# A change to a kernel

A Trainium2 kernel in raw Bass. Each change is traced through the code before it is run; then its result is given, and at the end why.

## The inputs

From the reference program:

~~~python
D_MODEL = 2048
BATCH = 1
SEQ = 512
DEPTH = 1
HEAD_DIM = 128
N_FOX_HEADS = 8
N_NSA_HEADS = 8
N_NSA_KV_HEADS = 2
NSA_GROUP = N_NSA_HEADS // N_NSA_KV_HEADS
FOX_WIDTH = N_FOX_HEADS * HEAD_DIM
NSA_WIDTH = N_NSA_HEADS * HEAD_DIM
NSA_KV_WIDTH = N_NSA_KV_HEADS * HEAD_DIM
MIX_WIDTH = FOX_WIDTH + NSA_WIDTH
N_BRANCH = 3
CMP_BLOCK = 32
CMP_STRIDE = 16
SEL_BLOCK = 64
N_SEL = 8
WINDOW = 512
Q_BLOCK = 128
N_BUCKETS = 32
MAX_DISTANCE = 128
D_FF = -(-(8 * D_MODEL) // (3 * 256)) * 256
N_MOD = 6
IN_SPLITS = (FOX_WIDTH, FOX_WIDTH, FOX_WIDTH, N_FOX_HEADS, NSA_WIDTH,
             N_BRANCH * NSA_KV_WIDTH, N_BRANCH * NSA_KV_WIDTH, N_BRANCH * N_NSA_HEADS)
IN_WIDTH = 3 * FOX_WIDTH + N_FOX_HEADS + NSA_WIDTH + 2 * N_BRANCH * NSA_KV_WIDTH + N_BRANCH * N_NSA_HEADS
SCALE = HEAD_DIM ** -0.5
EPS = 1e-6
NEG = -1e30
FORCE = 1e6
kernel_name = 'hymba_fox_nsa_adaln_block'
_drawn_inputs = setup_inputs
def setup_inputs(seed: int = 0) -> dict:
    key = jax.random.key(seed)
    ks = jax.random.split(key, 20)
    nrm = lambda k, shape, sc: jax.random.normal(k, shape, jnp.float32) * sc
    gain = lambda k, shape: 1.0 + 0.02 * jax.random.normal(k, shape, jnp.float32)
    return {
        'x': nrm(ks[0], (BATCH, SEQ, D_MODEL), 1.0),
        'c': nrm(ks[1], (BATCH, D_MODEL), 1.0),
        'ada_w': nrm(ks[2], (DEPTH, D_MODEL, N_MOD * D_MODEL), 0.02),
        'ada_b': nrm(ks[3], (DEPTH, N_MOD * D_MODEL), 0.02),
        'norm1_gain': gain(ks[4], (DEPTH, D_MODEL)),
        'norm2_gain': gain(ks[5], (DEPTH, D_MODEL)),
        'w_in': nrm(ks[6], (DEPTH, D_MODEL, IN_WIDTH), D_MODEL ** -0.5),
        'fox_f_bias': jax.random.uniform(ks[7], (DEPTH, N_FOX_HEADS), jnp.float32, 1.0, 4.0),
        'fox_q_gain': gain(ks[8], (DEPTH, HEAD_DIM)),
        'fox_k_gain': gain(ks[9], (DEPTH, HEAD_DIM)),
        'nsa_q_gain': gain(ks[10], (DEPTH, HEAD_DIM)),
        'nsa_k_gain': gain(ks[11], (DEPTH, N_BRANCH, HEAD_DIM)),
        'nsa_cmp_pos': nrm(ks[12], (DEPTH, 2, CMP_BLOCK, HEAD_DIM), 0.1),
        'nsa_cmp_w1': nrm(ks[13], (DEPTH, 2, CMP_BLOCK * HEAD_DIM, HEAD_DIM), (CMP_BLOCK * HEAD_DIM) ** -0.5),
        'nsa_cmp_w2': nrm(ks[14], (DEPTH, 2, HEAD_DIM, HEAD_DIM), HEAD_DIM ** -0.5),
        'rel_bias': nrm(ks[15], (N_BUCKETS, N_NSA_HEADS), 0.1),
        'mix_out_gain': gain(ks[16], (DEPTH, MIX_WIDTH)),
        'w_out': nrm(ks[17], (DEPTH, MIX_WIDTH, D_MODEL), MIX_WIDTH ** -0.5),
        'ffn_w_gate': nrm(ks[18], (DEPTH, D_MODEL, D_FF), D_MODEL ** -0.5),
        'ffn_w_up': nrm(jax.random.fold_in(ks[18], 1), (DEPTH, D_MODEL, D_FF), D_MODEL ** -0.5),
        'ffn_w_down': nrm(ks[19], (DEPTH, D_FF, D_MODEL), D_FF ** -0.5),
    }
def setup_inputs(seed=0):
    import zlib
    import numpy as np
    out = dict(_drawn_inputs(seed))
    spreads = {}
    factors = {'norm1_gain': 7.249,
     'norm2_gain': 4.745,
     'fox_q_gain': 8.0,
     'fox_k_gain': 8.0,
     'nsa_q_gain': 8.0,
     'nsa_k_gain': 8.0,
     'rel_bias': 6.188,
     'mix_out_gain': 5.473}
    for name, (base, spread) in spreads.items():
        noise = np.random.default_rng([zlib.crc32(name.encode()), seed]).standard_normal(out[name].shape)
        drawn = base * np.exp(spread * noise) if base else spread * noise
        out[name] = jnp.asarray(drawn.astype(out[name].dtype))
    for name, factor in factors.items():
        out[name] = (out[name] * factor).astype(out[name].dtype)
    return out
~~~

## The kernel

This version passes the check below. Parts that the changes do not touch are left out, as marked.

~~~python
from contextlib import ExitStack
import numpy as np
import concourse.bass as bass
from concourse import mybir
F32 = mybir.dt.float32
F32R = mybir.dt.float32r
BF16 = mybir.dt.bfloat16
ALU = mybir.AluOpType
ACT = mybir.ActivationFunctionType
AX = mybir.AxisListType
P = 128
S = 512
ST = S // P
D = 2048
KT = D // P
NH = 8
DFF = 5632
NBUCKET, MAXDIST = 32, 128
CB, CS = 32, 16
NCMP = (S - CB) // CS + 1
SCALE = P ** -0.5
EPS = 1e-6
NEG = -1e30
# ... lines 24 to 28 left out
CW = 512
NSTAGE, NW = 4, 2
GCH = KT // CK
# ... lines 32 to 38 stand in the diff
S_AT = {3: (0, 0), 2: (1, 0), 1: (2, 0), 0: (2, 256)}
T_AT = {0: (3, 0), 1: (4, 0), 3: (4, 384), 2: (5, 0)}
T_SB = {0: 0, 1: 512, 3: 896, 2: 1024}
P_SB = {3: 0, 2: 512, 1: 896, 0: 1152}
ACW = 256
ADA_STEPS = 128
# ... lines 45 to 56 left out
def hybrid_layer(nc, A, out):
    with ExitStack() as ctx:
        base = (nc.sbuf_base + 63) // 64 * 64
        RH, RQ = base, base + 65536
        RW = RQ + 57344
        RX = RW + 32768
        RM = RX + 32768
        def at(name, shape, dt, offset):
            return nc.alloc_sbuf_tensor_at(name, shape, dt, offset=offset)
        def sem(name):
            return ctx.enter_context(nc.semaphore(name))
# ... lines 68 to 71 left out
        sq_first = at("sq_first", [P, D], F32, RH + 32768)
        rel = at("rel", [P, NH, S], F32, RH + 16384)
        probc = at("probc", [P, 2, ST, 4, NCMP + 1], F32, RH + 49152)
        probcT = at("probcT", [P, 2, S], F32, RH + 53248)
        vcz = at("vcz", [P, 2, 4, P], F32, RH + 57344)
        cmp_bias = at("cmp_bias", [P, NH, CBW], F32, RH + 61440)
# ... lines 78 to 84 stand in the diff
        partial = at("partial", [P, S], F32, RQ + 12288)
        wsmall_hi = at("wsmall_hi", [P, KT, NSMALL], F32R, RQ + 49152)
# ... lines 87 to 95 left out
        nv = at("nv", [P, ST, CW], F32, RQ + 49152)
# ... lines 97 to 123 left out
        acc = at("acc", [P, 2, D], F32, RM)
        m = RM + 16384
        def small(name, shape, dt=F32):
            nonlocal m
            size = 2 if dt == BF16 else 4
            for n in shape[1:]:
                size *= n
            t = at(name, shape, dt, m)
            m += (size + 31) // 32 * 32
            return t
        par = small("par", [P, NPAR])
        adab = small("adab", [P, 96])
        mod = small("mod", [P, 6, KT])
# ... lines 137 to 142 left out
        ones = ones_r[:, :].bitcast(F32)
        identb = small("identb", [P, P], BF16)
        maskb = small("maskb", [P, P], BF16)
        eps = small("eps", [P, 1])
        ssx = small("ssx", [P, ST])
        rx = small("rx", [P, ST])
        nmax = small("nmax", [P, ST])
# ... lines 150 to 155 stand in the diff
        ssf = small("ssf", [P, S])
        assert m <= nc.sbuf_usable_end, m - nc.sbuf_usable_end
        parn = at("parn", [NPAR, P], F32, RM)
        adabn = at("adabn", [96, P], F32, RM + 512)
        cposn = at("cposn", [2 * CB, P], F32, RM + 1024)
# ... lines 161 to 167 stand in the diff
        hid2 = at("hid2", [P, 2, 2 * NCMP], F32, RX + 30720)
        PS = ctx.enter_context(nc.psum_tensor("PS", [P, 8, S], F32))
# ... lines 170 to 176 stand in the diff
        first_in = [sem(f"ada_first_in{b}") for b in range(4)]
        par_t, par_done, act_s, dve_s = sem("par_t"), sem("par_done"), sem("act_self"), sem("dve_self")
# ... lines 179 to 185 stand in the diff
        h_full, h_hi, h_lo = sem("h_full"), sem("h_hi"), sem("h_lo")
        ws_hi, ws_lo, small_pe = sem("ws_hi"), sem("ws_lo"), sem("small_pe")
# ... lines 188 to 193 left out
        bank_free = [sem(f"bank_free{b}") for b in range(8)]
# ... lines 195 to 197 left out
        ada_acc = sem("ada_acc")
# ... lines 199 to 205 left out
            sem(n) for n in ("unfolded", "hid_pe", "hid_exp", "hid_done", "kcv_pe",
                             "kc_copied", "kc_squared", "kc_ss", "kc_r", "kc_ready", "vc_ready"))
# ... lines 208 to 214 stand in the diff
        xT_in = [sem(f"xT_in{i}") for i in range(4)]
        x1_sq, x1_acc = sem("x1_sq"), sem("x1_acc")
        ssh_pe, rh_done, h2_t, h2_hi, h2_lo = sem("ssh_pe"), sem("rh_done"), sem("h2_t"), sem("h2_hi"), sem("h2_lo")
# ... lines 218 to 263 left out
        UF = NH
# ... lines 265 to 278 left out
        def _(sp):
# ... lines 280 to 289 left out
            sp.dma_start(relb[0:NBUCKET, :], A["rel_bias"]).then_inc(lines_in, 16)
            sp.dma_start(onehot[:, :], A["bucket_onehot"]).then_inc(lines_in, 16)
# ... lines 292 to 295 left out
            for j in range(GCH):
                for s in range(4):
                    if j >= 1:
                        sp.wait_ge(first_acc, KT * (j - 1) + 4 * (s + 1))
                    for comp in range(2):
                        c0 = D * comp + ACW * j
                        sp.dma_start(ada_first[s][:, :, comp, :], ada_p[:, 4 * s:4 * s + 4, c0:c0 + ACW]
                                     ).then_inc(first_in[s], 16)
                    if s == 1:
                        for g in range(2):
                            c = 2 * j + g
                            free_stage(c)
                            c0 = group_cols(g)[0][0]
# ... lines 309 to 317 stand in the diff
                comp, k, half = 2 + a // 32, a % 32 // 2, a % 2
                c0 = D * comp + 1024 * half
                sp.dma_start(ada_ring[:, a % 3, :], ada_t[k, :, c0:c0 + 1024]).then_inc(ada_in[a % 3], 16)
            def project_in(g):
                for j in range(GCH):
                    c = GCH * g + j
                    free_stage(c)
                    if g == 6 and j == NSTAGE:
                        sp.wait_ge(pv_done, UF)
# ... lines 327 to 329 left out
                    if len(pieces) == 2:
                        for (c0, n), n0, landed in zip(pieces, (0, 256), (split_in, stage_in)):
                            sp.dma_start(stage[:, c % NSTAGE, :, n0:n0 + n],
                                         w_in_t[:, CK * j:CK * j + CK, c0:c0 + n]).then_inc(landed[c % NSTAGE], 16)
                    else:
                        c0, n = pieces[0]
                        sp.dma_start(stage[:, c % NSTAGE, :, :],
                                     w_in_t[:, CK * j:CK * j + CK, c0:c0 + n]).then_inc(stage_in[c % NSTAGE], 16)
                    if g == 2 and j == 3:
                        sp.dma_start(wsmall[:, :, 0:8], w_in_t[:, :, C_FF:C_FF + 8]).then_inc(small_in, 16)
                        sp.dma_start(wsmall[:, :, 8:32], w_in_t[:, :, C_NG:C_NG + 24]).then_inc(small_in, 16)
# ... lines 341 to 347 stand in the diff
            for g in range(2, 11):
                project_in(g)
# ... lines 350 to 357 stand in the diff
                                                   ap=[[NREV - 1, P], [1, S]])).then_inc(rel_in[h], 16)
            bias_of_head(0)
            for i in range(8):
                b, js = i // 4, slice(8 * (i % 4), 8 * (i % 4) + 8)
                sp.dma_start(w1[b][:, js, :], A["nsa_cmp_w1"][0, b].rearrange("(j d) n -> d j n", d=P)[:, js, :]
# ... lines 363 to 369 stand in the diff
            for g in range(G_OUT, G_FF):
                for j in range(GCH):
                    c = GCH * g + j
                    free_stage(c)
                    c0 = CW * (g - G_OUT)
                    sp.dma_start(stage[:, c % NSTAGE, :, :],
                                 w_o_t[:, CK * j:CK * j + CK, c0:c0 + CW]).then_inc(stage_in[c % NSTAGE], 16)
# ... lines 377 to 389 left out
            def rows_of_down(i, c):
                for j in range(GCH):
                    sp.wait_ge(w_lo, c + j - NSTAGE + 1)
                    c0 = CW * (j // 2)
# ... lines 394 to 420 left out
        def _(pe):
            mm, tr = nc.tensor.matmul, nc.tensor.transpose
# ... lines 423 to 426 left out
            tr(PS[:, 2, 0:2 * CB], cposn[:, :], ident[0:2 * CB, 0:2 * CB]).then_inc(par_t, 1)
            for t in range(ST):
                pe.wait_ge(x_in[t], 16)
            for k in range(KT):
                if k == 0:
                    pe.wait_ge(par_done, 3)
                if k >= 8:
                    pe.wait_ge(xt_sb, k - 7)
# ... lines 435 to 438 left out
            n = NREV // 2
            for b in range(2):
                pe.wait_ge(xt_sb, 8 + b + 1)
                mm(PS[0:NH, b, 0:n], relb[:, :], onehot[:, n * b:n * (b + 1)], start=True, stop=True).then_inc(line_pe, 1)
            pe.wait_ge(diag_done, ST)
            pe.wait_ge(xt_sb, KT)
# ... lines 445 to 456 stand in the diff
                rlo = hlo[:, k, :] if rlo is None else rlo
                mm(PS[:, b, :], whi[:, slot, kk, cols], rhi, start=start, stop=False)
                mm(PS[:, b, :], whi[:, slot, kk, cols], rlo, start=False, stop=False)
                return mm(PS[:, b, :], wlo[:, slot, kk, cols], rhi, start=False, stop=stop)
# ... lines 461 to 465 left out
            def first_groups():
                def shift_and_scale(j):
                    pe.wait_ge(first_acc, KT * (j + 1))
                    if j == 0:
                        pe.wait_ge(bank_free[7], 1)
                    if j >= 2:
                        pe.wait_ge(part_out, j - 1)
                    for n in range(2 * CK):
                        for half in range(2):
                            last = mm(PS[:, 7, n:n + 1], acc_first[:, half, P * n:P * (n + 1)], ones[:, 0:1],
# ... lines 476 to 482 stand in the diff
                        for t in range(4):
                            b = 4 * g + t
                            if j == 0 and b < 7:
                                pe.wait_ge(bank_free[b], 1)
                            if b == 7:
                                pe.wait_ge(mod_ready, min(j + 2, GCH))
# ... lines 489 to 503 left out
            def small_columns():
                pe.wait_ge(ws_lo, 1)
                pe.wait_ge(bank_free[7], uses(3))
# ... lines 507 to 511 left out
            def gemm(c, first_bank, free, tile, chunks=GCH, mid=None, mid_at=3, before=None, guard=None):
                for j in range(chunks):
                    pe.wait_ge(w_lo, c + j + 1)
                    for t in range(4):
                        if j == 0:
                            pe.wait_ge(bank_free[first_bank + t], free)
# ... lines 518 to 529 left out
            def squares(g):
                for t in range(4):
# ... lines 532 to 534 left out
                    mm(PS[:, bank(g, t), :], ones_r[:, :], sq_lo[:, t, :], start=False, stop=True).then_inc(ss_pe, 1)
            def project_in(g):
                mid = (lambda: squares(g - 1)) if g - 1 in NORMED and g != 6 else None
                gemm(GCH * g, bank(g, 0), uses(g), tokens_tile if g in NATURAL else columns_tile, mid=mid, mid_at=4,
                     guard=(lambda: pe.wait_ge(small_out, 1)) if g == 3 else None)
            def scores(u, q_of, k_of, bias=None):
                for i, t in enumerate(TS):
                    if u not in (0, UF):
                        pe.wait_ge(s_exp if u < UF else s_max, 4 * (u - 1) + (i + 1 if i < 2 else 4))
                    b, c0 = S_AT[t]
# ... lines 545 to 550 left out
            def transposes(u):
# ... lines 552 to 554 left out
                for i, t in enumerate(TS):
                    pe.wait_ge(p_done, 4 * u + i + 1)
                    for kb in range(t + 1):
                        b, c0 = T_AT[kb]
                        c0 += P * (t - kb)
# ... lines 560 to 572 stand in the diff
            for g in range(2, 6):
                project_in(g)
# ... lines 575 to 579 left out
            for b in range(8):
                pe.wait_ge(bank_free[b], uses(6 + b // 4))
# ... lines 582 to 592 left out
            for h in range(NH + 1):
# ... lines 594 to 597 left out
                if h >= 1:
                    values(h - 1, lambda kb, h=h - 1: fv[:, kb, P * h:P * (h + 1)], True, True).then_inc(pv_done, 1)
                if h < NH:
                    transposes(h)
                    pe.wait_ge(gates_nat, 1)
                    pe.wait_ge(ada_acc, ADA_STEPS // 2)
# ... lines 604 to 606 left out
                    if h == NH - 1:
                        last.then_inc(mod2_pe, 1)
            def fox_mean():
                pe.wait_ge(ss_acc, NH)
                pe.wait_ge(gates_nat, 1)
                pe.wait_ge(mod2_done, 1)
                mm(PS[:, 7, :], ones[:, :], ssf[:, :], start=True, stop=True).then_inc(ssy_pe, 1)
# ... lines 614 to 618 left out
            for b in range(8):
                pe.wait_ge(bank_free[b], uses(12 - b // 4))
            def nsa_scores(h, win):
                kv = h // 4
                scores(UF + 2 * h + win, lambda t: nq[:, h, P * t:P * (t + 1)],
                       lambda n: nk[:, 2 * win + kv, 0:n])
            def cmp_scores(hg):
# ... lines 626 to 628 left out
                else:
                    pe.wait_ge(pct_sb, hg)
                for t in range(ST):
                    for i in range(4):
                        n = 4 * (3 - t) + i
                        last = mm(PS[:, 7, NSMALL * n:NSMALL * n + NCMP],
                                  nq[:, 4 * hg + i, P * t:P * (t + 1)], kc[:, hg, 0:NCMP], start=True, stop=True)
                last.then_inc(sc_pe, 1)
            def cmp_transposes(hg):
                pe.wait_ge(pc_done, hg + 1)
                for t in range(ST):
# ... lines 640 to 654 stand in the diff
                    if j % 8 == 0:
                        pe.wait_ge(w1_in[4 * b + j // 8], 16)
                    last = mm(PS[:, 7, 64 * b:64 * b + 2 * NCMP], w1[b][:, j, :], unfold[:, b, j, :],
                              start=(j == 0), stop=(j == CB - 1))
            last.then_inc(hid_pe, 1)
# ... lines 660 to 665 stand in the diff
                          w2[:, 1, :], start=True, stop=True)
            last.then_inc(kcv_pe, 1)
            transposes(UF)
            pe.wait_ge(kc_sq, 1)
            mm(PS[:, 6, 64:64 + 2 * NCMP], ones[:, :], hid2[:, 0, :], start=True, stop=True).then_inc(kc_ss, 1)
            cmp_scores(0)
            for step in range(1, 2 * NH + 1):
                if step < 2 * NH - 1:
                    nsa_scores((step + 1) // 2, (step + 1) % 2)
                if step in CMP_AT:
                    cmp_transposes(CMP_AT.index(step))
                h, win = divmod(step - 1, 2)
# ... lines 678 to 685 stand in the diff
                if step < 2 * NH:
                    transposes(UF + step)
                if step == CMP_AT[1] - 2:
                    cmp_scores(1)
            def nsa_mean():
                pe.wait_ge(ss_acc, 2 * NH)
                mm(PS[:, 0, :], ones[:, :], ssn[:, :], start=True, stop=True).then_inc(ssy_pe, 1)
            pe.wait_ge(o_sb, 2 * NH)
            for g in range(G_OUT, G_FF):
                if g == G_OUT + 1:
                    pe.wait_ge(ry_done, 2)
                gemm(GCH * g, bank(g, 0), uses(g), columns_tile,
                     before=(lambda k: pe.wait_ge(y_lo, k + 1)) if g == G_OUT else None,
                     mid=nsa_mean if g == G_OUT else None, mid_at=0)
            pe.wait_ge(x1_acc, KT - 4)
            pe.wait_ge(bank_free[0], uses(16))
            mm(PS[:, 0, :], ones[:, :], ssf[:, :], start=True, stop=False)
            for t in range(4):
                pe.wait_ge(x1_sq, KT - 4 + t + 1)
                last = mm(PS[:, 0, :], ones[:, :], x1_sqt[:, t, :], start=False, stop=t == 3)
# ... lines 706 to 713 left out
            def down_group(c, dg, first, used, lots=None, mid=None):
                for half in range(2):
                    j = 2 * dg + half
                    pe.wait_ge(w_lo, c + j + 1)
                    for t in range(4):
                        if half == 0:
                            pe.wait_ge(bank_free[first + t], used)
# ... lines 721 to 741 left out
            def by_token(dg, first):
                for t in range(4):
                    pe.wait_ge(bank_free[(0, 4, 0, 0)[dg] + t], final[dg])
                for t in range(ST):
                    b = first + t
                    if dg == 0:
                        pe.wait_ge(bank_free[b], final[1])
# ... lines 749 to 763 left out
        def _(act):
# ... lines 765 to 772 left out
            f(t16[:, :], par[:, R_C:R_C + KT], ACT.Exp, scale=-1.0).then_inc(exp_c, 1)
# ... lines 774 to 776 left out
            for k in range(KT):
                act.wait_ge(xt_pe, k + 1)
                f(xt0[:, k, :], PS[:, k % 8, :], ACT.Copy).then_inc(xt_sb, 1)
            for b in range(2):
# ... lines 781 to 788 stand in the diff
                    act.wait_ge(split_in[c % NSTAGE], 16 * (c % GCH // NSTAGE + 1))
                act.wait_ge(stage_in[c % NSTAGE], 16 * (c // NSTAGE + 1))
                if c >= NW:
                    act.wait_ge(w_used, c - NW + 1)
                f(whi[:, c % NW, :, :], stage[:, c % NSTAGE, :, :], ACT.Copy).then_inc(w_hi, 1)
            def hi_at(c, j):
                act.wait_ge(stage_in[j % NSTAGE], (c + j - j % NSTAGE) * 4 + 16)
                act.wait_ge(w_used, c + j - NW + 1)
                f(whi[:, j % NW, :, :], stage[:, j % NSTAGE, :, :], ACT.Copy).then_inc(w_hi, 1)
# ... lines 798 to 805 left out
            def norm_factors(g):
                for t in range(4):
# ... lines 808 to 812 left out
                    f(rb[:, t, :], PS[:, b, :], ACT.Ln, bias=eps[:, :], scale=1.0 / P).then_inc(bank_free[b], 1)
                    act.wait_ge(bank_free[b], uses(g + 2))
                    f(rb[:, t, :], rb[:, t, :], ACT.Exp, scale=-0.5).then_inc(r_done, 1)
            def project_in(g):
                for j in range(2 if g in (2, 6) else 0, GCH):
# ... lines 818 to 820 left out
                    if g == 2 and j == 6:
                        act.wait_ge(small_in, 32)
                        f(wsmall_hi[:, :, :], wsmall[:, :, :], ACT.Copy).then_inc(ws_hi, 1)
# ... lines 824 to 829 left out
            for j in range(GCH):
                hi(2 * j)
                act.wait_ge(mod_ready, j + 1)
                for k in (2 * j, 2 * j + 1):
# ... lines 834 to 836 left out
                    f(h1t[:, k % 4, :], xn[:, k, :], ACT.Identity, bias=mod[:, 0, k:k + 1],
                      scale=mod[:, 1, k:k + 1]).then_inc(h_full, 1)
# ... lines 839 to 850 stand in the diff
            hi(2 * GCH + 1)
            norm_factors(0)
            square_tiles(1)
            def gates():
# ... lines 855 to 859 left out
                f(fb[:, :], fb[:, :], ACT.Ln, bias=ones[0:NH, 0:1]).then_inc(fexp, 1)
            for g in range(2, 6):
                project_in(g)
            def exp_tiles(u, tiles=range(ST)):
                for i in tiles:
                    t = TS[i]
                    fox = u < UF
                    b, c0 = S_AT[t]
# ... lines 868 to 874 left out
            def transposed_out(u, blocks):
                for kb in blocks:
                    if u >= 2:
                        act.wait_ge(pv_done, u - 1)
                    act.wait_ge(t_pe, 4 * u + (2 if kb == 2 else 4))
                    b = T_AT[kb][0]
                    n = S - P * kb if kb else S
                    f(probT[u % 2][:, T_SB[kb]:T_SB[kb] + n], PS[:, b, 0:n], ACT.Copy).then_inc(t_act, 1)
            def head_out(n, dst):
                if n < UF:
                    act.wait_ge(pv_done, n + 1)
                else:
                    act.wait_ge(o_pe, n - UF + 1)
# ... lines 888 to 906 left out
            head_out(NH - 1, fq[:, NH - 1, :])
# ... lines 908 to 913 stand in the diff
            act.wait_ge(kc_copied, 1)
            f(hid2[:, 0, :], PS[:, 6, 0:2 * NCMP], ACT.Square).then_inc(kc_sq, 1)
            act.wait_ge(kc_ss, 1)
            f(hid2[:, 1, :], PS[:, 6, 64:64 + 2 * NCMP], ACT.Ln, bias=eps[:, :], scale=1.0 / P).then_inc(kc_ln, 1)
            act.wait_ge(kc_ln, 1)
            f(hid2[:, 1, :], hid2[:, 1, :], ACT.Exp, scale=-0.5).then_inc(kc_r, 1)
            def mixed_hi(k):
                act.wait_ge(y_full, k + 1)
                f(hhi[:, k, :], (fq if k < NH else nq)[:, k % NH, :], ACT.Copy).then_inc(y_hi, 1)
            for step in range(2 * NH):
                h, win = divmod(step, 2)
# ... lines 925 to 934 left out
                if step + 1 in CMP_AT:
                    hg = CMP_AT.index(step + 1)
                    act.wait_ge(pct_pe, hg + 1)
                    f(probcT[:, hg, :], PS[:, 7, :], ACT.Copy).then_inc(pct_sb, 1)
# ... lines 939 to 1008 left out
        def _(dve):
            v = nc.vector
            own = [0]
            def then(ins):
                own[0] += 1
                ins.then_inc(dve_s, 1)
                dve.wait_ge(dve_s, own[0])
# ... lines 1016 to 1112 left out
            def unfolded(i):
                b, kv = i // 2, i % 2
# ... lines 1115 to 1176 left out
            def score_tile(u, i, h):
                t = TS[i]
                b, c0 = S_AT[t]
# ... lines 1180 to 1220 left out
            v.tensor_scalar(of_cmp, of_cmp, rowok[:, 0:1], None, ALU.mult).then_inc(gates_nat, 1)
# ... lines 1222 to 1229 left out
            dve.wait_ge(mod2_pe, 1)
            v.tensor_tensor(mod[:, 2:4, :], PS[:, 7, 128:128 + 2 * KT].rearrange("p (c k) -> p c k", c=2),
                            adab[:, 2 * KT:4 * KT].rearrange("p (c k) -> p c k", c=2), ALU.add).then_inc(mod2_done, 1)
# ... lines 1233 to 1237 left out
            tiles_out(10)
            def gate_at(h, branch):
# ... lines 1240 to 1246 stand in the diff
                then(v.reciprocal(hid2[:, b, :], hid2[:, b, :]))
# ... lines 1248 to 1256 stand in the diff
                                    PS[:, 7, 64:64 + 2 * NCMP].rearrange("p (v c) -> p v c", v=2).unsqueeze(2)
                                    .to_broadcast([P, 2, 4, NCMP]), ALU.mult).then_inc(hid_done, 1)
            dve.wait_ge(kcv_pe, 1)
            dve.wait_ge(hid_done, 2)
            kcs = PS[:, 6, 0:2 * NCMP].rearrange("p (h c) -> p h c", h=2)
            v.tensor_scalar(kc[:, :, 0:NCMP], kcs, par[:, R_NK:R_NK + 1], None, ALU.mult).then_inc(kc_copied, 1)
            for kv in range(2):
# ... lines 1264 to 1279 stand in the diff
                                  ap=[near.ap[0], [8, ST], [CBW, 4], [1, NCMP]])
                p = probc[:, hg, :, :, 0:NCMP]
                then(v.tensor_tensor(p, s, by_tile, ALU.add))
                then(v.tensor_reduce(cmax[:, hg, :, :], p, AX.X, ALU.max))
                v.tensor_tensor(p, p, cmax[:, hg, :, :].unsqueeze(3).to_broadcast([P, ST, 4, NCMP]),
                                ALU.subtract).then_inc(sc_sub, 1)
            def cmp_weights(hg):
# ... lines 1287 to 1292 left out
                v.tensor_tensor(p, p, c.unsqueeze(3).to_broadcast([P, ST, 4, NCMP]), ALU.mult).then_inc(pc_done, 1)
            for step in range(2 * NH):
                h, win = divmod(step, 2)
# ... lines 1296 to 1300 left out
                if step + 2 in CMP_AT:
                    cmp_probs(CMP_AT.index(step + 2))
                if step + 1 in CMP_AT:
                    cmp_weights(CMP_AT.index(step + 1))
# ... lines 1305 to 1312 stand in the diff
                    mixed(k, False)
                if k > NH:
                    mixed(k - 1, True)
                    if k % 2 == 0:
                        lo(GCH * G_OUT + k // 2 - 1)
            def x1_tiles(g):
                dve.wait_ge(xT_in[g - G_OUT], 16)
                for t in range(4):
                    n = 4 * (g - G_OUT) + t
                    await_tile(dve, g, t)
                    v.scalar_tensor_tensor(out=xT[:, n, :], in0=PS[:, bank(g, t), :], scalar=mod[:, 2, n:n + 1],
                                           in1=xT[:, n, :], op0=ALU.mult, op1=ALU.add).then_inc(bank_free[bank(g, t)], 1)
                for n in range(4 * (g - G_OUT), 4 * (g - G_OUT) + 4) if g < G_FF - 1 else ():
# ... lines 1326 to 1328 left out
                    else:
                        dve.wait_ge(x1_acc, n)
                        v.tensor_tensor(ssf[:, :], ssf[:, :], x1_sqt[:, n % 4, :], ALU.add).then_inc(x1_acc, 1)
# ... lines 1332 to 1341 left out
            for k in range(KT + 1):
                if k < KT:
                    if k >= 4:
                        dve.wait_ge(h2_lo, k - 3)
                    v.scalar_tensor_tensor(out=h2t[:, k % 4, :], in0=xT[:, k, :], scalar=mod[:, 4, k:k + 1],
                                           in1=ssf[:, :], op0=ALU.mult, op1=ALU.mult).then_inc(h2_t, 1)
# ... lines 1348 to 1403 left out
        def _(pool):
            g = nc.gpsimd
            done = [0]
            def then(ins):
                done[0] += 1
                ins.then_inc(pool_s, 1)
                pool.wait_ge(pool_s, done[0])
# ... lines 1411 to 1416 stand in the diff
            then(g.affine_select(out=slots[:, :], in_=slots[:, :], pattern=[[NSMALL, 4]], compare_op=ALU.is_ge,
                                 fill=0.0, base=NCMP - 1, channel_multiplier=-1))
# ... lines 1419 to 1421 left out
            then(g.memset(relb[NBUCKET:NBUCKET + 1, :], NEG))
            then(g.tensor_copy(identb[:, :], ident[:, :]))
            then(g.memset(maskb[:, :], 0.0))
            then(g.affine_select(out=maskb[:, :], in_=maskb[:, :], pattern=[[-1, P]], compare_op=ALU.is_ge,
                                 fill=NEG, base=0, channel_multiplier=1))
            then(g.memset(rowok[:, :], 1.0))
            g.affine_select(out=rowok[:, 0:1], in_=rowok[:, 0:1], pattern=[[0, 1]], compare_op=ALU.is_ge,
                            fill=0.0, base=-(CB - 1), channel_multiplier=1).then_inc(consts, 1)
            pool.wait_ge(bank_free[7], 1)
            for k in range(KT):
                pool.wait_ge(xt_sb, k + 1)
                g.tensor_tensor(xn[:, k, :], xt0[:, k, :], ssf[:, :], ALU.mult).then_inc(xn_done, 1)
# ... lines 1434 to 1448 left out
            for q in range(3):
                last = g.affine_select(out=sel[:, :, :], in_=sel[:, :, :], pattern=[[-1, NH], [0, P]],
                                       compare_op=ALU.not_equal, fill=1.0, base=-32 * q, channel_multiplier=1)
# ... lines 1452 to 1454 left out
            def sum_squares(n, dst):
# ... lines 1456 to 1458 left out
                else:
                    pool.wait_ge(ss_acc, n)
                    g.tensor_tensor(dst[:, :], dst[:, :], o_sq[:, :], ALU.add).then_inc(ss_acc, 1)
# ... lines 1462 to 1464 left out
                sum_squares(h, ssf)
# ... lines 1466 to 1472 stand in the diff
                    sum_squares(UF + h - 1, ssn)
# ... lines 1474 to 1501 left out
~~~

## The check

Each version is built for the chip and then run in the instruction-level simulator with its race detector on. The run must end, and the outputs must be finite and agree with the reference within bounds. A version can fail by a data race, a semaphore race, a deadlock, NaN or inf, wrong values, a read of memory that it has not written, or a refusal by the build. The simulator fills memory that was never written with NaN and refuses most reads of bytes that still belong to an earlier tile.

## Change 1, to the kernel above

~~~diff
--- before.py
+++ after.py
@@ -32,7 +32,7 @@
 G_OUT, G_FF = 11, 15
 NFB = DFF // CW
 NREV, NFWD = 640, 992
-CBW = NCMP + 8 * (ST - 1)
+CBW, NLAG = 56, 8
 R_C, R_N1, R_N2, R_MIX, R_FQ, R_FK, R_NQ, R_NK = 0, 16, 32, 48, 64, 65, 66, 67
 NPAR = 70
 TS = (3, 2, 1, 0)
@@ -78,7 +78,7 @@
         hidv = at("hidv", [P, 2, 4, NCMP + 1], F32, RH + 63232)
         cmax = at("cmax", [P, 2, ST, 4], F32, RH + 64256)
         csum = at("csum", [P, 2, ST, 4], F32, RH + 64384)
-        cgate = at("cgate", [P, 2, ST, 4], F32, RH + 64512)
+        shift = at("shift", [P, 3 * P], F32, RH + 49152)
         w1 = [at(f"w1_{b}", [P, CB, P], F32, RH + 32768 * b) for b in range(2)]
         xt0 = at("xt0", [P, KT, S], F32, RQ + 16384)
         acc_first = at("acc_first", [P, 2, 2 * ACW], F32, RQ + 8192)
@@ -150,6 +150,7 @@
         psum_row = small("psum_row", [P, ST])
         rinv = small("rinv", [P, ST])
         slots = small("slots", [P, 4])
+        lags = small("lags", [P, NLAG + 1, NH])
         gate = small("gate", [P, ST, NSMALL])
         rowok = small("rowok", [P, ST])
         kc = small("kc", [P, 2, NCMP + 1])
@@ -161,7 +162,6 @@
         relb = at("relb", [NBUCKET + 1, NH], F32, RM + 1536)
         onehot = at("onehot", [NBUCKET + 1, NREV + NFWD], F32, RM + 2048)
         line = at("line", [NH, NREV], F32, RM + 2048 + 6656)
-        bias_out = at("bias_out", [P, NH, CBW], F32, RM + 2048 + 6656 + 2560)
         diag = at("diag", [P, ST, P], F32, RX + 24576)
         w2 = at("w2", [P, 2, P], F32, RX + 29184)
         hid = at("hid", [P, 2 * NCMP], F32, RX + 30208)
@@ -170,7 +170,6 @@
         xT_d = nc.dram_tensor("xT_d", [P, KT * S], F32, kind="Internal").ap()
         line_d = nc.dram_tensor("line_d", [NH, NREV], F32, kind="Internal").ap()
         skew_d = nc.dram_tensor("skew_d", [NH, P, NREV], F32, kind="Internal").ap()
-        bias_d = nc.dram_tensor("bias_d", [P, NH * CBW], F32, kind="Internal").ap()
         consts = sem("consts")
         par_in, lines_in, small_in = sem("par_in"), sem("lines_in"), sem("small_in")
         x_in = [sem(f"x_in{t}") for t in range(ST)]
@@ -179,7 +178,6 @@
         exp_c = sem("exp_c")
         first_acc = sem("first_acc")
         line_pe, line_sb, line_out = sem("line_pe"), sem("line_sb"), sem("line_out")
-        bias_pe, skew_out = sem("bias_pe"), sem("skew_out")
         xt_pe, xt_sb, xt_out = sem("xt_pe"), sem("xt_sb"), sem("xt_out")
         rx_done, diag_done, rb_pe, xn_done = sem("rx_done"), sem("diag_done"), sem("rb_pe"), sem("xn_done")
         mod_pe, mod_ready, part_out, small_out = sem("mod_pe"), sem("mod_ready"), sem("part_out"), sem("small_out")
@@ -208,7 +206,7 @@
         sc_pe, sc_sub, sc_exp, pc_done, pct_pe, pct_sb, pads = (sem(n) for n in (
             "cmp_scores", "cmp_shifted", "cmp_exp", "cmp_probs", "cmp_transposed", "cmp_transposed_sb", "cmp_pads"))
         pv_done, ry_ln, rh_ln, kc_ln = (sem(n) for n in ("pv_done", "ry_ln", "rh_ln", "kc_ln"))
-        cmpb_in = sem("cmpb_in")
+        lags_ready, table_pe, table_sb = sem("lags_ready"), sem("table_pe"), sem("table_sb")
         mod2_pe, mod2_done, mod3_pe = sem("mod2_pe"), sem("mod2_done"), sem("mod3_pe")
         y_full, y_hi, y_lo = sem("y_full"), sem("y_hi"), sem("y_lo")
         ssy_pe, ry_done = sem("ssy_pe"), sem("ry_done")
@@ -309,9 +307,8 @@
                             sp.dma_start(stage[:, c % NSTAGE, :, :],
                                          w_in_t[:, CK * j:CK * j + CK, c0:c0 + CW]).then_inc(stage_in[c % NSTAGE], 16)
                 if j == 2:
-                    sp.wait_ge(line_sb, 3)
+                    sp.wait_ge(line_sb, 2)
                     sp.dma_start(line_d, line[:, :]).then_inc(line_out, 16)
-                    sp.dma_start(bias_d, bias_out[:, :, :].rearrange("p h w -> p (h w)")).then_inc(line_out, 16)
             def ada(a):
                 if a >= 3:
                     sp.wait_ge(ada_acc, a - 2)
@@ -341,7 +338,7 @@
                     if g == 2 and j == 1:
                         sp.dma_start(xT_d, xt0[:, :, :].rearrange("p k s -> p (k s)")).then_inc(xt_out, 16)
                         sp.wait_ge(h_lo, KT)
-                        sp.wait_ge(line_out, 32)
+                        sp.wait_ge(line_out, 16)
                     if g != 6 or j >= NSTAGE:
                         for a in plan[g, j]:
                             ada(a)
@@ -350,8 +347,8 @@
                 if g == 6:
                     for h in range(NH):
                         sp.dma_start(skew_d[h], bass.AP(tensor=line_d.tensor, offset=h * NREV,
-                                                        ap=[[0, P], [1, NREV]])).then_inc(skew_out, 16)
-            sp.wait_ge(skew_out, 16 * NH)
+                                                        ap=[[0, P], [1, NREV]])).then_inc(line_out, 16)
+            sp.wait_ge(line_out, 16 * (NH + 1))
             sp.wait_ge(w_used, 11 * GCH)
             def bias_of_head(h):
                 sp.dma_start(rel[:, h, :], bass.AP(tensor=skew_d.tensor, offset=h * P * NREV + P - 1,
@@ -363,7 +360,6 @@
                              ).then_inc(w1_in[i], 16)
                 if i == 3:
                     sp.dma_start(w2[:, :, :], A["nsa_cmp_w2"][0].rearrange("b d n -> d b n")).then_inc(w2_in, 16)
-            sp.dma_start(cmp_bias[:, :, :].rearrange("p h w -> p (h w)"), bias_d).then_inc(cmpb_in, 16)
             for h in range(1, NH):
                 bias_of_head(h)
             w_o_t = w_o.rearrange("(k p) n -> p k n", p=P)
@@ -445,12 +441,12 @@
             for t in range(ST):
                 last = mm(PS[:, 7, P * t:P * (t + 1)], ones[:, :], diag[:, t, :], start=True, stop=True)
             last.then_inc(rb_pe, 1)
-            def bias_columns(ws):
-                for w in ws:
-                    c0 = NREV + S - 1 + P * (ST - 1) - (CB - 1) - CS * w
-                    last = mm(PS[:, 2, NH * w:NH * (w + 1)], onehot[:, c0:c0 + P], relb[:, :], start=True, stop=True)
-                last.then_inc(bias_pe, 1)
-            bias_columns(range(CBW // 2))
+            pe.wait_ge(xt_sb, 8 + 3)
+            for i in range(NLAG):
+                c0 = NREV + P * (NLAG - 1 - i)
+                n = min(P, NREV + NFWD - c0)
+                last = mm(PS[0:n, 2, NH * i:NH * (i + 1)], onehot[:, c0:c0 + n], relb[:, :], start=True, stop=True)
+            last.then_inc(line_pe, 1)
             def columns_tile(b, slot, kk, t, k, start, stop, rhi=None, rlo=None):
                 cols = slice(P * t, P * (t + 1))
                 rhi = hhi[:, k, :] if rhi is None else rhi
@@ -476,7 +472,6 @@
                                       start=half == 0, stop=half == 1)
                     last.then_inc(mod_pe, 1)
                 shift_and_scale(0)
-                bias_columns(range(CBW // 2, CBW))
                 for j in range(GCH):
                     for g in range(2):
                         pe.wait_ge(w_lo, 2 * j + g + 1)
@@ -560,13 +555,15 @@
                         c1 = parts(t)[0] + P * kb
                         last = tr(PS[:, b, c0:c0 + P], prob[u % 2][:, c1:c1 + P], ident[:, :])
                     last.then_inc(t_pe, 1)
-            def values(u, v_of, start, stop):
+            def values(u, v_of, start, stop, beside=None):
                 pe.wait_ge(t_act, 2 * (u + 1))
                 pe.wait_ge(t_dve, u + 1)
                 for kb in range(4):
                     n = S - P * kb
                     last = mm(PS[:, 6, P * kb:S], v_of(kb), probT[u % 2][:, T_SB[kb]:T_SB[kb] + n],
                               start=start and kb == 0, stop=stop and kb == 3)
+                    if beside is not None:
+                        beside(kb)
                 return last
             first_groups()
             squares(0)
@@ -640,15 +637,22 @@
                     last = tr(PS[:, 7, P * t:P * (t + 1)],
                               probc[:, hg, 3 - t, :, :].rearrange("p i c -> p (i c)"), ident[:, :])
                 last.then_inc(pct_pe, 1)
-            def modulation_sums():
-                pe.wait_ge(ada_acc, ADA_STEPS)
-                for n in range(2 * KT):
-                    last = mm(PS[:, 7, 128 + n:129 + n], acc[:, n // KT, P * (n % KT):P * (n % KT + 1)],
-                              ones[:, 0:1], start=True, stop=True)
-                last.then_inc(mod3_pe, 1)
+            def modulation_sum(n):
+                return mm(PS[:, 7, n:n + 1], acc[:, n // KT, P * (n % KT):P * (n % KT + 1)], ones[:, 0:1],
+                          start=True, stop=True)
+            def bias_table():
+                pe.wait_ge(pads, 1)
+                for s in range(8):
+                    o = PS[:, 6, 7 * NH * s:7 * NH * (s + 1)]
+                    near = 96 - CS * s
+                    low, high = (near + P, 1), (near, 0) if near >= 0 else (near + 2 * P, 2)
+                    for c0, i in (low, high):
+                        last = mm(o, shift[:, c0:c0 + P], lags[:, i:i + 7, :].rearrange("p i h -> p (i h)"),
+                                  start=i == 1, stop=i != 1)
+                last.then_inc(table_pe, 1)
             pe.wait_ge(norm_done, 28)
             nsa_scores(0, 0)
-            modulation_sums()
+            bias_table()
             pe.wait_ge(unf, 4)
             for b in range(2):
                 for j in range(CB):
@@ -660,6 +664,7 @@
             nsa_scores(0, 1)
             pe.wait_ge(hid_done, 2)
             pe.wait_ge(w2_in, 16)
+            pe.wait_ge(table_sb, 1)
             mm(PS[:, 6, 0:2 * NCMP], w2[:, 0, :], hid[:, :], start=True, stop=True)
             for kv in range(2):
                 last = mm(PS[:, 7, 256 + P * kv:256 + P * (kv + 1)], hidv[:, kv, :, :].rearrange("p i c -> p (i c)"),
@@ -678,8 +683,14 @@
                 kv = h // 4
                 if win == 0 and h >= 1:
                     pe.wait_ge(o_sb, UF + h)
-                values(UF + step - 1, lambda kb, c0=2 * P * win + P * kv: nv[:, kb, c0:c0 + P],
-                       win == 0, False).then_inc(pv_done, 1)
+                if step == NH:
+                    pe.wait_ge(pct_sb, 2)
+                    pe.wait_ge(ada_acc, ADA_STEPS)
+                sums = range(4 * (step - NH), 4 * (step - NH) + 4) if NH <= step < 2 * NH else None
+                values(UF + step - 1, lambda kb, c0=2 * P * win + P * kv: nv[:, kb, c0:c0 + P], win == 0, False,
+                       (lambda kb: modulation_sum(sums[kb])) if sums else None).then_inc(pv_done, 1)
+                if step == 2 * NH:
+                    modulation_sum(0).then_inc(mod3_pe, 1)
                 if win == 1:
                     pe.wait_ge(pct_sb, kv + 1)
                     mm(PS[:, 6, :], vcz[:, kv, h % 4, :], probcT[:, kv, :], start=False, stop=True).then_inc(o_pe, 1)
@@ -781,8 +792,15 @@
                 act.wait_ge(line_pe, b + 1)
                 n = NREV // 2
                 f(line[:, n * b:n * (b + 1)], PS[0:NH, b, 0:n], ACT.Copy).then_inc(line_sb, 1)
+            act.wait_ge(line_pe, 3)
+            act.wait_ge(lags_ready, 1)
+            n = NREV + NFWD - (NREV + P * (NLAG - 1))
+            f(lags[0:n, 0, :], PS[0:n, 2, 0:NH], ACT.Copy).then_inc(lags_ready, 1)
+            f(lags[:, 1:NLAG, :], PS[:, 2, NH:NH * NLAG].rearrange("p (i h) -> p i h", h=NH),
+              ACT.Copy).then_inc(lags_ready, 1)
             act.wait_ge(line_sb, 2)
-            for b in (0, 1, 3, 4, 5, 6):
+            act.wait_ge(lags_ready, 3)
+            for b in range(7):
                 act.sem_inc(bank_free[b], 1)
             def hi(c):
                 if c // GCH == 9:
@@ -839,12 +857,6 @@
                 for k in (2 * j, 2 * j + 1):
                     act.wait_ge(h_full, k + 1)
                     f(hhi[:, k, :], h1t[:, k % 4, :], ACT.Copy).then_inc(h_hi, 1)
-                if j == 0:
-                    act.wait_ge(bias_pe, 2)
-                    f(bias_out[:, :, :], PS[:, 2, 0:NH * CBW].rearrange("p (w h) -> p h w", h=NH),
-                      ACT.Copy).then_inc(line_sb, 1)
-                    act.wait_ge(line_sb, 3)
-                    act.sem_inc(bank_free[2], 1)
                 hi(2 * j + 1)
             square_tiles(0)
             hi(2 * GCH)
@@ -908,6 +920,9 @@
             for g in range(6, 11):
                 project_in(g)
             exp_tiles(UF)
+            act.wait_ge(table_pe, 1)
+            f(cmp_bias[:, :, :].rearrange("p h (m s) -> p s m h", s=8),
+              PS[:, 6, 0:7 * 8 * NH].rearrange("p (s m h) -> p s m h", s=8, h=NH), ACT.Copy).then_inc(table_sb, 1)
             act.wait_ge(hid_pe, 1)
             for b in range(2):
                 f(hid2[:, b, :], PS[:, 7, 64 * b:64 * b + 2 * NCMP], ACT.Exp, scale=-1.0).then_inc(hid_exp, 1)
@@ -1240,7 +1255,7 @@
                 return lambda t: gate[:, 3 - t, NH + 3 * h + branch:NH + 3 * h + branch + 1]
             dve.wait_ge(consts, 1)
             unit_scores(UF, 0, gate_at(0, 1))
-            dve.wait_ge(pads, 1)
+            dve.wait_ge(pads, 2)
             for b in range(2):
                 dve.wait_ge(hid_exp, 2)
                 then(v.tensor_scalar(hid2[:, b, :], hid2[:, b, :], 1.0, None, ALU.add))
@@ -1248,9 +1263,6 @@
                 if b == 0:
                     v.tensor_tensor(hid[:, :], hid2[:, b, :], PS[:, 7, 0:2 * NCMP], ALU.mult).then_inc(hid_done, 1)
                 else:
-                    dve.wait_ge(mod3_pe, 1)
-                    then(v.tensor_tensor(mod[:, 4:6, :], PS[:, 7, 128:128 + 2 * KT].rearrange("p (c k) -> p c k", c=2),
-                                         adab[:, 4 * KT:6 * KT].rearrange("p (c k) -> p c k", c=2), ALU.add))
                     v.tensor_tensor(hidv[:, :, :, 0:NCMP],
                                     hid2[:, b, :].rearrange("p (v c) -> p v c", v=2).unsqueeze(2).to_broadcast(
                                         [P, 2, 4, NCMP]),
@@ -1264,16 +1276,14 @@
                 v.tensor_tensor(vcz[:, kv, :, :],
                                 PS[:, 7, 256 + P * kv:256 + P * (kv + 1)].unsqueeze(1).to_broadcast([P, 4, P]),
                                 slots[:, :].unsqueeze(2).to_broadcast([P, 4, P]), ALU.mult).then_inc(vc_ready, 1)
-            then(v.scalar_tensor_tensor(out=mod[:, 4, :], in0=mod[:, 4, :], scalar=1.0, in1=par[:, R_N2:R_N2 + KT],
-                                        op0=ALU.add, op1=ALU.mult))
             dve.wait_ge(kc_r, 1)
             dve.wait_ge(kc_copied, 1)
             v.tensor_tensor(kc[:, :, 0:NCMP], kc[:, :, 0:NCMP], hid2[:, 1, :].rearrange("p (h c) -> p h c", h=2),
                             ALU.mult).then_inc(kc_ready, 1)
             def cmp_probs(hg):
                 dve.wait_ge(sc_pe, hg + 1)
-                dve.wait_ge(pads, 2)
-                dve.wait_ge(cmpb_in, 16)
+                dve.wait_ge(pads, 3)
+                dve.wait_ge(table_sb, 1)
                 s = PS[:, 7, :].rearrange("p (t i n) -> p t i n", t=ST, i=4)[:, :, :, 0:NCMP]
                 near = cmp_bias[:, 4 * hg:4 * hg + 4, :]
                 by_tile = bass.AP(tensor=near.tensor, offset=near.offset,
@@ -1305,8 +1315,14 @@
                 if win == 1 and h == NH - 2:
                     lo(GCH * G_OUT)
                     lo(GCH * G_OUT + 1)
+            dve.wait_ge(mod3_pe, 1)
+            then(v.tensor_tensor(mod[:, 4:6, :], PS[:, 7, 0:2 * KT].rearrange("p (c k) -> p c k", c=2),
+                                 adab[:, 4 * KT:6 * KT].rearrange("p (c k) -> p c k", c=2), ALU.add))
+            v.scalar_tensor_tensor(out=mod[:, 4, :], in0=mod[:, 4, :], scalar=1.0, in1=par[:, R_N2:R_N2 + KT],
+                                   op0=ALU.add, op1=ALU.mult).then_inc(mod_ready, 1)
             lo(GCH * G_OUT + 2)
             lo(GCH * G_OUT + 3)
+            dve.wait_ge(mod_ready, GCH + 1)
             dve.wait_ge(y_lo, NH)
             for k in range(NH, KT + 1):
                 if k < KT:
@@ -1411,6 +1427,7 @@
             then(g.memset(ident[:, :], 0.0))
             then(g.affine_select(out=ident[:, :], in_=ident[:, :], pattern=[[-1, P]], compare_op=ALU.not_equal,
                                  fill=1.0, base=0, channel_multiplier=1))
+            g.memset(lags[:, :, :], 0.0).then_inc(lags_ready, 1)
             then(g.memset(slots[:, :], 1.0))
             then(g.affine_select(out=slots[:, :], in_=slots[:, :], pattern=[[-NSMALL, 4]], compare_op=ALU.is_ge,
                                  fill=0.0, base=0, channel_multiplier=1))
@@ -1466,7 +1483,11 @@
             for group in (6, 7, 8):
                 squares_low(group)
             pool.wait_ge(w_used, 11 * GCH)
+            then(g.memset(shift[:, :], 0.0))
+            g.affine_select(out=shift[:, :], in_=shift[:, :], pattern=[[-1, 3 * P]], compare_op=ALU.not_equal,
+                            fill=1.0, base=P, channel_multiplier=1).then_inc(pads, 1)
             g.memset(hidv[:, :, :, :], 0.0).then_inc(pads, 1)
+            pool.wait_ge(table_pe, 1)
             g.memset(probc[:, :, :, :, :], 0.0).then_inc(pads, 1)
             for h in range(NH):
                 if h >= 1:
~~~

### Trace

Step 1. Hunks in order.
- CBW becomes 56 (was 31+24=55), and NLAG=8.
- `cgate` is dropped. `shift` [P,384] is placed at RH+49152, over `probc`.
- `lags` [P,9,8] joins the small area. `bias_out`, `bias_d`, `bias_pe`, `skew_out` and `cmpb_in` go. `lags_ready`, `table_pe` and `table_sb` come.
- SP: `line_sb` wait 2, `line_out` 16, skew DMAs count on `line_out` up to 144, bias DMAs removed.
- PE: eight lag matmuls into bank 2 replace `bias_columns`. `bias_table` uses bank 6. Modulation sums move from before the hidden GEMM to steps 8..16, bank 7 columns 0..31. `values` gains `beside`.
- ACT: copies lags, frees banks 0..6 together, copies the table to `cmp_bias`.
- DVE: `pads` thresholds move up, and the mod[4:6] work moves after the NSA loop.
- Pool: memsets `lags`, builds `shift`, waits `table_pe` before clearing `probc`.

Step 2. Space. `cmp_bias` takes 8*56*4=1792 bytes from RH+61440 and ends at 63232, exactly where `hidv` starts. `shift` takes 1536 bytes, ending at RH+50688; `w1[1]` ends at RH+49152. `lags` adds 288 bytes; the small-area total cannot be formed, since declarations are left out.

Step 3. Are the lag blocks right? i=0: c0=NREV+896, n=min(128,96)=96. i=7: c0=NREV, n=128. So `lags[r,i]`=L[128(7-i)+r]. ACT's n is 992-896=96, matching. Slot 8 and rows 96..127 of slot 0 stay zero from the Pool memset, so no NaN can enter a product. Bank 2's last transpose is k=10; `pe.wait_ge(xt_sb, 8 + 3)` covers it.

Step 4. Is the table the old table? The old column w was L[864-16w+p]. With w=8m+s and near=96-16s this is L[128(6-m)+near+p]. `shift[r,j]` is 1 where j=r+128.
- s=0: near=96. Low has c0=224, i=1, so r=96+p for p<32, slot 1+m, value L[128(6-m)+96+p]. High has c0=96, i=0, r=p-32, slot m: the same index.
- s=6: near=0; the high half selects nothing, c0=0.
- s=7: near=-16; low c0=112, high c0=240, i=2, r=p+112 for p<16, slot 2+m, the same index. The slice ends at 9, the size of `lags`.

Low starts and high accumulates on columns whose bits low has just set; later starts clear bits, not data, as the Trainium skill's "PSUM — Partial Sum Buffer" page states. The 448 columns fit one bank, and the copy's `(m s)` split is 7 by 8. Column 55 is unused: the largest read is 24+30=54.

Step 5. Order around `shift`, `lags` and `cmp_bias`. Pool waits `w_used` 88, waits for its memset through `then`, and the select raises `pads` to 1. PE waits 1, DVE waits 2 for `hidv` and 3 for `probc`. Can `hidv`'s increment reach PE first? Each Pool core takes instructions in order and completion needs all eight cores, so the select completes first. `probc` is cleared after `pool.wait_ge(table_pe, 1)`, so `shift` has been read. `lags_ready` goes 1 (Pool), then 2 and 3 (ACT, after its wait for 1); ACT waits 3 before its `bank_free` increments, and PE waits on those. Bank 6 is next written after `pe.wait_ge(table_sb, 1)`. DVE waits `table_sb` before reading `cmp_bias`. These close.

Step 6. `line_out`. The wait for 16 precedes any skew DMA, so only the line DMA meets it; 16*(NH+1)=144 is the total of nine DMAs. No partial count is waited on with several in flight.

Step 7. Modulation sums. Step 8 gives n=0..3, step 12 gives 16..19, step 15 gives 28..31; step 16 repeats n=0 and raises `mod3_pe`. All 32 columns are covered. The start flags land in bank 7 while `values` accumulates in bank 6, so its bits survive.

Is bank 7 idle from step 8? `pe.wait_ge(pct_sb, 2)` comes after that step's `cmp_transposes`; it is satisfiable if CMP_AT[1] is at most 8. CMP_AT stands in lines left out. If it were 9 or 10, PE would wait for a transpose it issues later; the printed code does not decide this.

Step 8. Who protects bank 7 after `mod3_pe`? The reader is now DVE after its loop:
`dve.wait_ge(mod3_pe, 1)` then `v.tensor_tensor(mod[:, 4:6, :], PS[:, 7, 0:2 * KT]...`.
That orders the sums before the read. The other direction needs PE's next bank 7 write to wait for DVE. The next GEMM is `gemm(GCH * g, bank(g, 0), uses(g), columns_tile, ...)` with g=G_OUT=11. `bank` is left out, but `uses(6 + b // 4)` and `uses(12 - b // 4)` pair even groups with banks 0..3 and odd with 4..7; `small_columns` waits `bank_free[7]` at `uses(3)`, agreeing. Group 11 therefore writes banks 4..7, and t=3 writes bank 7.

Step 9. What does that GEMM wait for, one wait at a time?
- `pe.wait_ge(o_sb, 2 * NH)`: ACT's copy of bank 6, following `o_pe`; it does not involve the DVE read.
- `bank_free[7]` at `uses(11)`: already waited for by PE before the NSA phase, through `uses(12 - b // 4)` with b=7, and the new read increments no `bank_free`. It blocks nothing.
- `w_lo` at 89: made by `lo(GCH * G_OUT)` inside the DVE loop at h=6, before the read.
- `y_lo` k+1 for k=0,1: fox heads. DVE itself waits `y_lo` at NH after the read, but the NSA halves come later in its stream; the printed post-loop code produces no `y_lo` for k below 8. The producer is in left-out lines.
- `nsa_mean` waits `ss_acc`, which Pool raises from the head outputs.
- `ry_done` applies from G_OUT+1 only.

`mod_ready` GCH+1, the increment that follows the read, is waited for by DVE alone in the printed code.

Step 10. Does later DVE work block chunk 0 in any case? `lo(GCH * G_OUT + 2)` follows the read, but it gates j=2 (`w_lo` 91). Chunks j=0 and j=1 use 89 and 90, and t=3 of j=0 already starts bank 7 afresh. So the PE write and the DVE read have no printed edge between them. Both cover all quadrants of the bank; that page says such overlap raises a collision, and PE could also overwrite columns 0..31 before they are read. In the old text the sums were read before `hid_done`, which PE waits for, so the earlier place had its edge.

Step 11. Remaining places. `mod[:,4]` is rebuilt after `then`, and `h2t` comes after the `mod_ready` wait. `acc` must now live until step 16; an alias over RM in the left-out declarations cannot be seen. No wait on a removed semaphore remains in the printed code.

Step 12. Weighing. The table arithmetic, `lags`, `shift` and the counters hold. The fault that follows from printed lines is the unordered pair on bank 7: DVE's read of the modulation sums against the first output-projection chunk. Timing may usually favour DVE, but a race detector goes by order. A hang through CMP_AT is only possible. The forecast is a data race.

Verdict before the run: it fails with a data race (chance of passing: 17 in 100).

### Result

The version failed with a data race.

~~~text
PsumBankConflict: PSUM bank conflict (core 0): PE WRITE(PS) and the earlier DVE READ(PS) both use PSUM bank 7, partitions 0-31, and nothing orders them: the earlier instruction is DVE instruction #886 and engine PE is only synchronized with DVE instructions through #885.
Prior Instruction I-10490 : DVE TensorTensor wait:S[mod3_pe]>=1 out=[dt.float32@mod_113_set+64:[[96, 128], [1, 32]]] in=[dt.float32@PS_set+3584:[[4096, 128], [1, 32]], dt.float32@adab_112_set+64:[[96, 128], [1, 32]]] op=AluOpType.add  update:S[dve_self]++1
Current Instruction I-4761 :  PE Matmult wait:S[bank_free7]>=6 out=[dt.float32@PS_set+3584:[[4096, 128], [1, 512]]] in=[dt.float32r@hhi_49_set:[[8192, 128], [1, 512]], dt.float32r@whi_85_set+384:[[2048, 128], [1, 128]]] start_tensor_calc=True stop_tensor_calc=False tile_size=(128, 128) tile_position=(0, 0) 
~~~

## Trying a fix

Steps 8 to 10 found this pair: DVE #886 reads `PS_set+3584`, the sums in bank 7, while PE's Matmult holding only `bank_free7` at 6 starts group 11 there; PE knows DVE through #885. PE must wait for `mod_ready` at `GCH + 1`, which follows the read.

~~~diff
--- before.py
+++ after.py
@@ -703,4 +703,5 @@
                 mm(PS[:, 0, :], ones[:, :], ssn[:, :], start=True, stop=True).then_inc(ssy_pe, 1)
             pe.wait_ge(o_sb, 2 * NH)
+            pe.wait_ge(mod_ready, GCH + 1)
             for g in range(G_OUT, G_FF):
                 if g == G_OUT + 1:
~~~

The add's `then` completes before the `mod_ready` increment, so PE's group 11 follows the read. No cycle shows: DVE's work up to that increment needs PE only through step 16, which precedes the new wait, and `lo(GCH * G_OUT + 2)` comes later. The increment follows those that earlier `mod_ready` waits count. What remains is a hidden alias over `acc`, or wrong values past this point; both look less likely than a pass. Chance of passing: 86 in 100.

The patched version passed the check.

The run confirms that the added wait orders the read before group 11 and that no deadlock or wrong value follows; the patched version was not run on a chip. The patch cures the fault. It stands before the whole loop, so the first tiles, in banks 4 to 6, also wait, although only bank 7 needs it; that overlap is given up. That DVE needs PE only through step 16 rested partly on left-out lines.

## Why change 1 failed

The deciding rule, from the message and the Trainium skill's "PSUM — Partial Sum Buffer" page, is that two engines' accesses to one bank and quadrant must be ordered, reads included. Before change 1 the same read stood ahead of DVE's second `hid_done` increment, and `pe.wait_ge(hid_done, 2)` ordered it. On a chip an overlap raises `PSUM_COLLISION` with wrong data; whether timing brings it about is not run.

The trace in hindsight. Steps 8 to 10 decided it, and they hold: the moved read raises no `bank_free`, and every wait of group 11's first chunk can be met without it.

Recounted and matching: 63232, 50688, 96 rows in slot 0, 864-16w, column 54, 144, `w_lo` 89, and sums 28..31 at step 15.

Step 7's possible hang through `CMP_AT` rested on left-out lines. PE reached the group 11 matmul in the first run, so it did not hang there. Step 8's `bank` and step 9's `y_lo` producer also rested on left-out lines; the message confirms the bank and that no such wait ordered the read. Step 11's `acc` alias stays unseen, but the patched version passed, so no such alias broke that run.

To carry over. When a PSUM access is moved later past an increment that another engine waits for, take the next access by another engine to that bank and quadrant, list the waits ahead of it in that engine's stream, and find one that only the moved access's completion, or something after it, can satisfy.
